# A change to a kernel

A Trainium2 kernel in Tile. Each change is traced through the code before it is run; then its result is given, and at the end why.

## The inputs

From the reference program:

~~~python
D_MODEL = 4096
BATCH = 1
SEQ = 256
DEPTH = 1
PLE_DIM = 256
EPS = 1e-6
NEG_INF = -1e30
MLA_HEADS = 16
Q_LORA = 1024
KV_LORA = 512
QK_NOPE = 128
QK_ROPE = 64
V_HEAD = 128
MLA_WIDTH = MLA_HEADS * V_HEAD
ROPE_THETA = 10000.0
Q_BLOCK = 128
DIL_HEADS = 16
DIL_HEAD_DIM = 128
DIL_WIDTH = DIL_HEADS * DIL_HEAD_DIM
DIL_PATTERNS = ((128, 1), (512, 4), (2048, 16))
ALIBI_MAX_BIAS = 8.0
MIX_WIDTH = MLA_WIDTH + DIL_WIDTH
IN_SPLITS = (Q_LORA, KV_LORA, QK_ROPE, MLA_WIDTH, DIL_WIDTH, DIL_WIDTH, DIL_WIDTH, DIL_WIDTH)
IN_WIDTH = sum(IN_SPLITS)
kernel_name = 'hybrid_mla_dilated_encoder_layer'
_drawn_inputs = setup_inputs
def setup_inputs(seed: int = 0) -> dict:
    key = jax.random.key(seed)
    ks = jax.random.split(key, 16)
    def dense(k, shape):
        return jax.random.normal(k, shape, jnp.float32) * shape[-2] ** -0.5
    def gain(k, shape):
        return 1.0 + 0.1 * jax.random.normal(k, shape, jnp.float32)
    return {
        'x': jax.random.normal(ks[0], (BATCH, SEQ, D_MODEL), jnp.float32),
        'p': jax.random.normal(ks[1], (DEPTH, BATCH, SEQ, PLE_DIM), jnp.float32),
        'positions': jnp.broadcast_to(jnp.arange(SEQ, dtype=jnp.int32)[None, :], (BATCH, SEQ)),
        'g_mix': gain(ks[2], (DEPTH, D_MODEL)),
        'w_in': dense(ks[3], (DEPTH, D_MODEL, IN_WIDTH)),
        'g_q_latent': gain(ks[4], (DEPTH, Q_LORA)),
        'w_uq': dense(ks[5], (DEPTH, Q_LORA, MLA_HEADS * (QK_NOPE + QK_ROPE))),
        'g_kv_latent': gain(ks[6], (DEPTH, KV_LORA)),
        'w_ukv': dense(ks[7], (DEPTH, KV_LORA, MLA_HEADS * (QK_NOPE + V_HEAD))),
        'g_out_mla': gain(ks[8], (DEPTH, MLA_WIDTH)),
        'g_out_dil': gain(ks[9], (DEPTH, DIL_WIDTH)),
        'w_out': dense(ks[10], (DEPTH, MIX_WIDTH, D_MODEL)),
        'w_ple': dense(ks[11], (DEPTH, PLE_DIM, D_MODEL)),
        'g_ple': gain(ks[12], (DEPTH, D_MODEL)),
        'w_ple_gate': dense(ks[13], (DEPTH, D_MODEL, D_MODEL)),
        'g_final': gain(ks[14], (D_MODEL,)),
    }
def setup_inputs(seed=0):
    import zlib
    import numpy as np
    out = dict(_drawn_inputs(seed))
    spreads = {}
    factors = {'g_ple': 3.513}
    for name, (base, spread) in spreads.items():
        noise = np.random.default_rng([zlib.crc32(name.encode()), seed]).standard_normal(out[name].shape)
        drawn = base * np.exp(spread * noise) if base else spread * noise
        out[name] = jnp.asarray(drawn.astype(out[name].dtype))
    for name, factor in factors.items():
        out[name] = (out[name] * factor).astype(out[name].dtype)
    return out
~~~

## The kernel

This version passes the check below. Parts that the changes do not touch are left out, as marked.

~~~python
import math
from contextlib import ExitStack
import numpy as np
import concourse.bass as bass
import concourse.tile as tile
from concourse import mybir
from concourse.masks import make_identity
from concourse._compat import with_exitstack
F32 = mybir.dt.float32
F32R = mybir.dt.float32r
I32 = mybir.dt.int32
AF = mybir.ActivationFunctionType
ALU = mybir.AluOpType
AX = mybir.AxisListType
P = 128
S = 256
NT = S // P
DM = 4096
HEADS = 16
Q_LORA, KV_LORA, NOPE, ROPE, HD = 1024, 512, 128, 64, 128
WIDTH = HEADS * HD
# ... lines 22 to 25 left out
OFF_GA = Q_LORA + KV_LORA + ROPE
OFF_Q, OFF_K, OFF_V, OFF_GB = (OFF_GA + i * WIDTH for i in range(1, 5))
# ... lines 28 to 30 left out
def constants():
    half = ROPE // 2
# ... lines 33 to 55 left out
        self.free = dict.fromkeys(self.SEEN, 0.0)
# ... lines 57 to 60 left out
    def made(self, tile_, tag, bufs=1):
# ... lines 62 to 67 left out
    def ready(self, tag, bufs=1):
# ... lines 69 to 73 left out
        lo = ap.offset % stride
        return ap.name, lo, lo + 1 + sum((n - 1) * abs(s) for s, n in list(ap.ap)[1:])
    def after(self, ap, engine, read, alone):
        name, lo, hi = self.place(ap)
# ... lines 78 to 85 left out
        name, lo, hi = self.place(ap)
# ... lines 87 to 95 left out
        at = self.free[engine]
# ... lines 97 to 100 left out
        self.free[engine] = at + us
# ... lines 102 to 112 left out
class Metered:
    def __init__(self, engine, key, clock):
        self.engine, self.key, self.clock = engine, key, clock
    def __getattr__(self, op):
        do = getattr(self.engine, op)
        def emit(out, *rest, **named):
# ... lines 119 to 123 left out
            key = self.key
# ... lines 125 to 136 left out
            elif key == "dve":
                half = op == "tensor_scalar" and not any(a.space == bass.MemoryType.PSUM for a in [out, *ins])
# ... lines 139 to 147 left out
        for name, key in (("vector", "dve"), ("scalar", "act"), ("tensor", "pe"), ("gpsimd", "pool"), ("sync", "sp")):
            setattr(self, name, Metered(getattr(nc, name), key, clock))
WP = ["wp"] * 3
# ... lines 151 to 154 left out
class Chunk:
    def __init__(self, src, nk, n, lhs, banks, done, needs=lambda j: (), per=2, ts=(0, 1), keep=None):
        self.src, self.nk, self.n, self.lhs, self.banks = src, nk, n, lhs, banks
        self.done, self.needs, self.per, self.ts, self.keep = done, needs, per, ts, keep
        self.ps, self.ring, self.ring_id, self.row = None, WP, None, lambda j: j
@with_exitstack
def encoder_layer(ctx: ExitStack, tc: tile.TileContext, x, p, positions, g_mix, w_in, g_q_latent, w_uq,
# ... lines 162 to 166 left out
    w_in, w_uq, w_ukv, w_out, w_ple, w_ple_gate = (w[0] for w in (w_in, w_uq, w_ukv, w_out, w_ple, w_ple_gate))
    cp = ctx.enter_context(tc.tile_pool(name="cp", bufs=1))
    wp = ctx.enter_context(tc.tile_pool(name="wp", bufs=3))
    sp = ctx.enter_context(tc.tile_pool(name="sp", bufs=1))
# ... lines 171 to 173 left out
    def slot(tag, shape, dtype=F32):
        names[tag] = names.get(tag, 0) + 1
        return clock.made(sp.tile([P, *shape], dtype, tag=tag, name=f"{tag}_{names[tag]}"), tag)
    def bank(tag, shape, bufs=1):
        names[tag] = names.get(tag, 0) + 1
        return clock.made(pp.tile([P, *shape], F32, tag=tag, name=f"{tag}_{names[tag]}", bufs=bufs), tag, bufs)
# ... lines 180 to 185 left out
    def split(hi, lo, src, scale=None):
# ... lines 187 to 192 left out
    def split_rows(hi, lo, src, scale):
        n = src.shape[1]
        for k in range(n):
            nc.scalar.activation(hi[:, k], src[:, k], AF.Copy, scale=scale[:, k:k + 1])
        for k in range(n):
            nc.vector.scalar_tensor_tensor(lo[:, k], src[:, k], scale[:, k:k + 1], plain(hi[:, k]), op0=ALU.mult,
                                           op1=ALU.subtract)
    def mm(ps, a, b, start, stop):
        (ah, al), (bh, bl) = a, b
        nc.tensor.matmul(ps, ah, bh, start=start, stop=False)
        nc.tensor.matmul(ps, ah, bl, start=False, stop=False)
        nc.tensor.matmul(ps, al, bh, start=False, stop=stop)
    ident = cp.tile([P, P], F32, name="ident")
# ... lines 206 to 210 left out
    def stat(n):
        lo = taken[0]
        taken[0] += n
        assert taken[0] <= 128
        return st[:, lo:lo + n]
# ... lines 216 to 219 left out
    G, at = {"mix": gT[:, :32]}, 0
    for key, g, n in rows:
        nc.gpsimd.dma_start(gains[at:at + n, 1, :], g[0].rearrange("(k p) -> k p", p=P))
        G[key] = gT[:, 32 + at:32 + at + n]
# ... lines 224 to 230 left out
    def turn_gains(i, at, n):
        tag = yield from turned()
        tp = bank(tag, [2 * S])
# ... lines 234 to 237 left out
    cc = cp.tile([P, NT, ROPE], F32, name="cc")
    ss = cp.tile([P, NT, ROPE], F32, name="ss")
    def rotary_tables():
        half = ROPE // 2
# ... lines 242 to 269 left out
    def rsqrt_mean(dst, total, n):
        w = dst.shape[1]
        a, t = rs_a[:, :w], rs_b[:, :w]
        nc.vector.tensor_scalar(a, total, 1.0 / n, EPS, op0=ALU.mult, op1=ALU.add)
        bits = dst.bitcast(I32)
        nc.vector.tensor_scalar(bits, a.bitcast(I32), 1, None, op0=ALU.logical_shift_right)
        nc.vector.tensor_scalar(bits, bits, -1.0, float(0x5F3759DF), op0=ALU.mult, op1=ALU.add)
        for _ in range(3):
            yield
            nc.vector.scalar_tensor_tensor(t, dst, -0.5, dst, op0=ALU.mult, op1=ALU.mult)
            nc.vector.tensor_tensor(t, t, a, op=ALU.mult)
            nc.vector.scalar_tensor_tensor(dst, t, 1.5, dst, op0=ALU.add, op1=ALU.mult)
    class Flags(set):
        at = {}
        def add(self, name):
            self.at[name] = clock.stage
            set.add(self, name)
    flags, urgent, waiting, running = Flags(), [], [], []
# ... lines 288 to 291 left out
        while any(t in locks for t in tags):
            yield
        locks.update(tags)
        at = max(clock.ready(t) for t in tags)
        yield Late(at) if tags[0] in ("s", "o") else at
    def give(*tags):
        locks.difference_update(tags)
    def turned():
        while True:
            open_ = [t for t in turns if t not in locks]
            if open_:
                tag = min(open_, key=clock.ready)
                locks.add(tag)
                yield Late(clock.ready(tag))
                return tag
            yield
    def awaited(*names):
        while not all(n in flags for n in names):
            yield
        yield max(flags.at[n] for n in names)
# ... lines 312 to 314 left out
    def spawn(task, later=False, first=False):
        urgent.append(task)
        due[task] = 0.0
        if later:
            lazy.add(task)
        if first:
            hot.add(task)
# ... lines 322 to 354 left out
    junk = cp.tile([P, 512], F32, name="junk")
# ... lines 356 to 358 left out
    def load_x(i):
        xs[i] = slot(f"T{i % 4}", [NT, 512])
# ... lines 361 to 365 left out
    def x_turn(b, tps):
        for k in range(2):
            for t in range(NT):
                c = (2 * (b % 2) + k) * P
                nc.tensor.transpose(tps[k][:, t * P:(t + 1) * P], xs[b // 2][:, t, c:c + P], ident)
    def x_square(b):
        i, o = divmod(b, 2)
        nc.scalar.activation(xjunk[:, o], xs[i][:, o], AF.Square, accum_out=sq[:, o, i:i + 1])
    def x_bank(b):
        tp = turn_bank([2, S])
        x_turn(b, (tp[:, 0], tp[:, 1]))
        kts = slice(2 * b, 2 * b + 2)
        at = slice(2 * b % 8, 2 * b % 8 + 2)
        split_rows(*(q[:, at] for q in xT[b // 4]), tp, G["mix"][:, kts])
        x_square(b)
        flags.add(("x", b))
    rx, rxq, rxh = stat(NT), stat(NT), stat(NT)
    def x_stats():
        tot = stat(NT)
        nc.vector.tensor_reduce(tot, sq, axis=AX.X, op=ALU.add)
        yield from rsqrt_mean(rx, tot, DM)
        nc.vector.tensor_scalar(rxq, rx, HD ** -0.5, None, op0=ALU.mult)
        nc.vector.tensor_scalar(rxh, rx, 0.5, None, op0=ALU.mult)
        flags.add("rx")
    def lhs_x(kt):
        return tuple(q[:, kt % 8] for q in xT[kt // 8])
# ... lines 392 to 462 stand in the diff
            tp = bank(tag, [2, S])
            for t in range(NT):
                nc.tensor.transpose(tp[:, 0, t * P:(t + 1) * P], rk[:, t].rearrange("p d r -> p (d r)"), ident)
# ... lines 466 to 473 stand in the diff
        if dil:
            tag = yield from turned()
            tp = bank(tag, [4, P])
            for t in range(NT):
                nc.tensor.transpose(tp[:, t], q_src(t), ident)
                nc.tensor.transpose(tp[:, NT + t], k_src(t), ident)
            flags.add(("took", dil, h))
            yield
            yield from take(f"T{h % 2}")
            qk = slot(f"T{h % 2}", [2, 4 * P], F32R)
            split(qk[:, 0], qk[:, 1], tp.rearrange("p a b -> p (a b)"))
            give(tag)
# ... lines 486 to 491 left out
        yield from take(at_s)
        s = bank(at_s, [NT, S])
# ... lines 494 to 501 left out
        flags.add(("scored", dil, h))
        if dil:
            give(f"T{h % 2}")
# ... lines 505 to 509 left out
        if not dil:
            nc.vector.tensor_reduce(nmax, s, axis=AX.X, op=ALU.max, negate=True)
            nc.vector.tensor_tensor(nmax, nmax, rqs, op=ALU.mult)
            for t in range(NT):
                nc.scalar.activation(e[:, t], s[:, t], AF.Exp, bias=nmax[:, t:t + 1], scale=rqs[:, t:t + 1],
                                     accum_out=l[:, t:t + 1])
            give(at_s)
        else:
            flat = "p a b -> p (a b)"
            nc.vector.scalar_tensor_tensor(e.rearrange(flat), E["d"][:, 0].rearrange(flat), -SLOPES[h],
                                           s.rearrange(flat), op0=ALU.mult, op1=ALU.add)
            give(at_s)
# ... lines 522 to 526 left out
            for t in range(NT):
                nc.vector.scalar_tensor_tensor(e[:, t], e[:, t], 1.0, E["d"][:, 1, t], op0=ALU.mult,
                                               op1=ALU.mult, accum_out=l[:, t:t + 1])
            nc.vector.reciprocal(rl, l)
        yield
        if not dil:
            nc.vector.reciprocal(rl, l)
        for t in range(NT):
            if dil:
                nc.scalar.activation(e[:, t], e[:, t], AF.Copy, scale=rl[:, t:t + 1])
# ... lines 537 to 539 left out
        tag = yield from turned()
        tp = bank(tag, [NT, S])
        for k in range(NT):
            for t in range(NT):
                nc.tensor.transpose(tp[:, k, t * P:(t + 1) * P], e[:, t, k * P:(k + 1) * P], ident)
        give(("e", i))
        yield
        yield from take(f"T{2 + h % 2}")
        pt = slot(f"T{2 + h % 2}", [2, NT, S], F32R)
# ... lines 549 to 555 stand in the diff
        while h and ("head", dil, h - 1) not in flags:
            yield
        yield from take(at_o)
        o = bank(at_o, [S])
        for k in range(NT):
            mm(o, v(k), tuple(pt[:, i, k] for i in range(2)), k == 0, k == NT - 1)
        give(f"T{2 + h % 2}")
        yield
        nc.scalar.activation(y, by_token(o) if dil else o, AF.Copy)
        sq = junk[:, S * i:S * (i + 1)] if h else acc
        nc.scalar.activation(sq, o, AF.Square)
        if h:
# ... lines 568 to 573 stand in the diff
        return y[h // 8][:, h % 8]
    HEADS_RING = WP + ["Ah1", "Al1"]
    def head_unit(name, load, product, tags, done):
        held, ps = [], []
        def step(j):
            box = []
            def get():
                box.append(clock.made(wp.tile([P, 2, Q], F32, tag="raw", name=f"raw_{name}_{j}", bufs=RAW), "raw", RAW))
                load(box[0], j)
            def run(hi, lo):
                held.append((hi, lo))
                if j == 0:
                    ps.extend(bank(tag, [2, S]) for tag in tags)
                    locks.update(tags)
                else:
                    product(held, ps)
            new = Step(get, lambda hi, lo: split(hi, lo, box[0]), run, ["latents"], 1, 48 * 0.119 * j)
# ... lines 591 to 596 left out
    def query_unit(i, tag):
        src = w_uq.rearrange("k (h c) -> k h c", c=NOPE + ROPE)
        def load(r, j):
            for h in range(2):
                nc.sync.dma_start(r.rearrange("p a (b c) -> p (a b) c", c=2 * NOPE)[:, :, h * NOPE:(h + 1) * NOPE],
                                  src[4 * P * j:4 * P * (j + 1), 2 * i + h, :NOPE].rearrange("(k p) c -> p k c", p=P))
        def product(held, ps):
            for h in range(2):
                for kt in range(8):
                    w = [q.rearrange("p a (b c) -> p (a b) c", c=2 * NOPE)[:, kt % 4, h * NOPE:(h + 1) * NOPE]
                         for q in held[kt // 4]]
                    mm(ps[0][:, h], w, [q[:, kt] for q in cT["q"]], kt == 0, kt == 7)
                    tick()
        def done(ps):
            while i > 1 and not all(("scored", 0, 2 * i - 3 - n) in flags for n in range(2)):
                yield
            if i == 0:
                E["q"], E["k"] = (slot(b, [2, 2, 2, S], F32R) for b in ("Ah2", "Al2"))
                E["t"] = slot("T4", [2, NT, S])
                E["v"] = slot("B1", [2, 2, NT, 2 * HD], F32R)
                for j in range(2):
                    ya[j] = slot(("Ah3", "Al3")[j], [8, S])
            q = E["q"][:, i % 2]
            split(q[:, 0], q[:, 1], ps[0])
            give(tag)
            flags.add(("uq", i))
            yield
        return head_unit(f"q{i}", load, product, [tag], done)
# ... lines 625 to 660 left out
    def turn_steps(n, tags):
        ps = {}
# ... lines 663 to 666 left out
                box.append(clock.made(wp.tile([P, 2, Q], F32, tag="raw", name=f"raw_r{n}_{j}", bufs=RAW), "raw", RAW))
# ... lines 668 to 688 left out
        def done():
            half = ROPE // 2
            for t in range(NT):
                turn = [a[:, t].unsqueeze(1).to_broadcast([P, 8, a.shape[-1]]) for a in (ss[:, :, :half], ss[:, :, half:], cc)]
                part = slot("T6", [2, 8, ROPE])
                own, other = part[:, 0], part[:, 1]
# ... lines 695 to 701 left out
                for j in range(2):
# ... lines 703 to 707 left out
                    tp = bank(tag, [4, P])
# ... lines 709 to 720 left out
    def y_stats(dil):
        while not all(("head", dil, h) in flags for h in range(HEADS)):
            yield
        yield from awaited(("head", dil, HEADS - 1))
        tag = yield from turned()
        tp = bank(tag, [2 * S])
# ... lines 727 to 733 left out
    def gate_rest(dil, c, u):
        while ("ry", dil) not in flags or (c and ("turned", dil, c - 1) not in flags):
            yield
        yield from awaited(("ry", dil))
# ... lines 738 to 740 left out
        for b in range(2):
            w = u[:, :, S * b:S * (b + 1)]
            tag = yield from turned()
            tp = bank(tag, [2, S])
# ... lines 745 to 758 left out
    def gate_mid(tags, blk, after=()):
        def task():
            while not all(f in flags for f in after):
                yield
            if len(tags) == 2:
                e = [slot(b, [NT, Q]) for b in tags]
            else:
                both = slot(tags[0], [2, NT, Q])
                e = [both[:, 0], both[:, 1]]
            blk.e, ps = e, blk.ps
            nc.scalar.activation(e[0][:, 0], ps["M1"], AF.Copy)
            for d, a, b in (((1, 1), (0, 0), "M6"), ((1, 0), (1, 1), "M5"), ((0, 1), (1, 1), "M7"),
                            ((1, 1), (0, 1), "M5")):
                nc.vector.tensor_tensor(e[d[0]][:, d[1]], e[a[0]][:, a[1]], ps[b], op=ALU.add)
            flags.add(("mid", blk.key))
            yield
        return task
    def gate_done(dil, c, blk, temps):
        def task():
            e, ps = blk.e, blk.ps
            for t, h, m in QUARTERS:
                nc.vector.tensor_tensor(e[h][:, t], e[h][:, t], ps[m], op=ALU.add)
            yield
            w = temps()
            for h in range(3):
                for t in range(NT):
                    if h:
                        nc.vector.scalar_tensor_tensor(e[h - 1][:, t], w[t], 1.0, e[h - 1][:, t], op0=ALU.add,
                                                       op1=ALU.mult)
                    if h < 2:
                        nc.scalar.activation(w[t], e[h][:, t], AF.Tanh, scale=rxh[:, t:t + 1])
                yield
            for h in range(2):
                spawn(gate_rest(dil, c + h, e[h]))
        return task
    Y_TAGS = "Ah0", "Al0", "B5", "Ah1", "Ah2", "Al2", "B1", "B0"
    def split_y(cs):
        for c in cs:
            while c == 3 and "spare" not in flags:
                yield
            while (("gated", 0, c - 4) if c > 3 else "x dead") not in flags:
# ... lines 800 to 802 left out
            for b in range(2):
                yield
                hi, lo = (q[:, 2 * b:2 * b + 2] for q in yT[c])
                if c > 3:
                    at = 4 * (c % 2) + 2 * b
                    split(hi, lo, ya[(c - 4) // 2][:, at:at + 2])
                else:
                    src = D["q", c // 2][c % 2][:, :, S * b:S * (b + 1)].rearrange("p t (h c) -> p h t c", h=2)
                    split(*(q.rearrange("p h (t c) -> p h t c", t=NT) for q in (hi, lo)), src)
# ... lines 812 to 818 stand in the diff
        return d_cols("q", h)
    def d_mid(key, blk):
        def task():
            tags = D_TAGS[key]
            if len(tags) == 2:
                d = [slot(b, [NT, 512]) for b in tags]
            else:
                both = slot(tags[0], [2, NT, 512])
                d = [both[:, 0], both[:, 1]]
            D[key] = d
            if key == ("v", 1):
                E["d"] = slot("T5", [2, NT, S])
                nc.gpsimd.dma_start(E["d"], c_dist)
            ps = blk.ps
            yield from awaited("rx")
            sc = [(rxq if key[0] == "q" else rx)[:, t:t + 1] for t in range(NT)]
            def add(h, t, m, old):
                nc.vector.scalar_tensor_tensor(d[h][:, t], ps[m], sc[t], old, op0=ALU.mult, op1=ALU.add)
            for t in range(NT):
                nc.scalar.activation(d[0][:, t], ps["M1"], AF.Copy, scale=sc[t])
            for t in range(NT):
                add(1, t, "M6", d[0][:, t])
            add(0, 1, "M7", d[1][:, 1])
            add(1, 0, "M5", d[1][:, 0])
            add(1, 1, "M5", d[0][:, 1])
            flags.add(("mid", key))
            yield
        return task
    def d_done(key, blk):
        def task():
            d = D[key]
            sc = [(rxq if key[0] == "q" else rx)[:, t:t + 1] for t in range(NT)]
# ... lines 851 to 863 stand in the diff
    x1T = {}
    r1h, r2 = stat(NT), stat(NT)
    def lhs_y(kt):
        return tuple(q[:, kt % 4] for q in yT[kt // 4])
    def load_res(c):
        before = {1: ("y_sums", 5), 6: ("pe", 1), 7: ("scored", 0, HEADS - 1)}.get(c)
        while not (before in flags if before else all(("head", 0, h) in flags for h in range(HEADS))):
            yield
        x1[c] = slot(f"T{c}", [NT, 512])
# ... lines 873 to 875 left out
    X1_TAGS = "Ah3", "Al3", ("B7a", "B7b"), "B4", "B6", "Al1", "B2", "B3"
# ... lines 877 to 884 left out
    def x1_turn(c):
        while c == 7 and ("x1_sums", FAST - 1) not in flags:
            yield
        hi, lo = x1_piece(c)
        for b in range(2):
            tag = yield from turned()
            tp = bank(tag, [2, S])
            for k in range(2):
                for t in range(NT):
                    col = (2 * b + k) * P
                    nc.tensor.transpose(tp[:, k, t * P:(t + 1) * P], x1[c][:, t, col:col + P], ident)
# ... lines 896 to 900 left out
        if c == 7:
            tot = stat(NT)
# ... lines 903 to 906 left out
    def half_o(c):
        def task(ps):
            yield from awaited(("res", c))
# ... lines 910 to 925 left out
    class Step:
        banks, holds = (), ()
# ... lines 928 to 932 left out
    Q = 512
    class Block:
# ... lines 935 to 957 left out
            r = clock.made(wp.tile([P, 2, Q], F32, tag="raw", name=f"raw_{kt}", bufs=RAW), "raw", RAW)
            nc.sync.dma_start(r.rearrange("p a b -> p (a b)"), self.w[kt * P:(kt + 1) * P, :])
            return r
        def plain_step(self, kt):
            box, first_ = [], self.late and kt == 16
            def run(hi, lo):
                a = [tuple(q[:, t * P:(t + 1) * P] for q in self.lhs(kt)) for t in range(NT)]
                order = ("M2", 0, 0), ("X", 1, 1), ("M3", 0, 1), ("M4", 1, 0)
                if first_:
                    order = order[0], order[3], order[1], order[2]
# ... lines 968 to 977 left out
        def fast_steps(self, j):
            r, T = [], []
            (A11, A21), (A12, A22) = [[lambda k=k, t=t: tuple(q[:, t * P:(t + 1) * P] for q in self.lhs(k))
                                       for t in range(NT)] for k in (2 * j, 2 * j + 1)]
            S = lambda n: (lambda: self.sums[j][n])
            def sub(dst, a, b):
                nc.vector.tensor_tensor(dst, a, b, op=ALU.subtract)
            def split1(hi, lo):
                if isinstance(self.tmp, tuple):
                    T.extend(slot(b, [2, Q]) for b in self.tmp)
                else:
                    both = slot(self.tmp, [4, Q])
                    T.extend((both[:, :2], both[:, 2:]))
                sub(T[0][:, 0], r[0][:, 1], r[0][:, 0])
                sub(T[0][:, 1], r[0][:, 1], r[1][:, 1])
                split(hi[:, 0], lo[:, 0], r[0][:, 0])
            def split2(hi, lo):
                nc.scalar.activation(hi, r[1], AF.Copy)
                sub(T[1][:, 0], r[1][:, 1], T[0][:, 0])
                sub(T[1][:, 1], r[1][:, 0], T[1][:, 0])
                nc.vector.tensor_tensor(lo, r[1], plain(hi), op=ALU.subtract)
            def run(*which):
                def go(hi, lo):
                    for i, (m, a) in enumerate(which):
# ... lines 1002 to 1004 left out
            more = [*needs, *self.turn_needs]
            return [
                self.step("M1", tuple(lambda k=k: r.append(self.load(k)) for k in (2 * j, 2 * j + 1)), split1, run(("M1", A11)), needs, 1, 0.69),
                self.step("M2 M3", None, split2, run(("M2", A12), ("M3", S(3))), needs, 1, 1.37),
                self.step("M5 M7", None, lambda hi, lo: split(hi, lo, T[0]), run(("M5", S(0)), ("M7", S(2))), more, 0, 1.37),
                self.step("M6 M4", None, lambda hi, lo: split(hi, lo, T[1]), run(("M6", S(1)), ("M4", A22)), more, 0, 1.37),
            ]
    def add_sums(n, pair, dst, tmp, name, out, free=lambda j: True):
        def task():
            def two(op, d, a, b):
                nc.vector.tensor_tensor(d, a, b, op=op)
            if isinstance(tmp, tuple):
                w = [slot(b, [8, P]) for b in tmp]
            else:
                both = slot(tmp, [2, 8, P])
                w = [both[:, 0], both[:, 1]]
            for j in range(n):
                while not free(j):
                    yield
                a, u = w[j % len(w)][:, :4], w[j % len(w)][:, 4:]
                hi, lo = (q.rearrange("p k (t c) -> p (k t) c", t=NT) for q in pair(j))
                two(ALU.add, a, plain(hi), plain(lo))
                two(ALU.add, u[:, 0], a[:, 1], a[:, 3])
                two(ALU.subtract, u[:, 1], u[:, 0], a[:, 0])
                two(ALU.subtract, u[:, 2], a[:, 1], a[:, 0])
                two(ALU.subtract, u[:, 3], a[:, 2], u[:, 1])
                yield
                d = dst(j)
                split(d[:, 0], d[:, 1], u)
                out[j] = [(d[:, 0, i], d[:, 1, i]) for i in range(4)]
                flags.add((name, j))
                yield
        return task()
    y_s, zy = {}, {}
    WIDE_O = 3
    def zy_dst(j):
        if j % 2 == 0:
            both = slot(("B6", "B2", "B3")[j // 2], [2, 2, 4, P], F32R)
            zy[j], zy[j + 1] = both[:, 0], both[:, 1]
        return zy[j]
    def y_sums():
        while not {("yT", 3), ("pe", 1)} <= flags:
            yield
        yield from add_sums(6, lambda j: [q[:, 2 * (j % 2):2 * (j % 2) + 2] for q in yT[j // 2]], zy_dst, ("T1",),
                            "y_sums", y_s, lambda j: j < 2 or ("uq", 7) in flags)
    def out_mid(k, blk):
        def task():
            ps, u = blk.ps, slot("Q0", [Q])
            x11, x21, x12, x22 = (x1[2 * k + h][:, t] for h in range(2) for t in range(NT))
            def add(d, a, b):
                nc.vector.tensor_tensor(d, a, b, op=ALU.add)
            nc.scalar.activation(u, ps["M1"], AF.Copy)
# ... lines 1057 to 1084 left out
    FAST, WIDE = 7, 3
# ... lines 1086 to 1109 left out
        ps = {}
# ... lines 1111 to 1113 left out
                box.append(clock.made(wp.tile([P, 2, Q], F32, tag="raw", name=f"raw_e{kt}", bufs=RAW), "raw", RAW))
# ... lines 1115 to 1162 left out
    def load_p():
# ... lines 1164 to 1170 left out
        tp = bank(tag, [2, S])
# ... lines 1172 to 1189 left out
    def done_g(c, ts=(0, 1)):
        lo, n = blocks[c]
        def task(ps):
# ... lines 1193 to 1205 left out
            for t in ts:
# ... lines 1207 to 1210 left out
                else:
                    nc.vector.scalar_tensor_tensor(u, xc, 1.0, xc, op0=ALU.mult, op1=ALU.mult,
                                                   accum_out=ss2[:, t, 8:9])
# ... lines 1214 to 1251 left out
    steps = []
    def add(ch, lo=0, hi=None):
        steps.extend((ch, j) for j in range(lo, ch.nk // ch.per if hi is None else hi))
    def cols(w, lo, n):
        return w[:, lo:lo + n]
# ... lines 1257 to 1260 left out
    def spread(n, lead, trail, extra=()):
        rest = 32 - 2 * n - lead - trail
        order, debt, k = ["c"] * lead, 0.0, 0
# ... lines 1264 to 1273 left out
        order += ["c"] * trail
        for at in extra:
            order.insert(at, "e")
        return order
    def lay(blk, order, mid, done, ple=None):
        last = max(i for i, o in enumerate(order) if o == "f")
        n = order.count("f") // 4
        fast = (x for j in range(n) for x in blk.fast_steps(j))
        rest = list(range(2 * n, 16)) + list(range(16, 32))
        if blk.late:
            rest = rest[16 - 2 * n:] + rest[:16 - 2 * n]
        plain_ = (x for kt in rest for x in blk.plain_step(kt))
        for i, kind in enumerate(order):
            new = {"f": lambda: [next(fast)], "c": lambda: [next(plain_)], "e": lambda: ple}[kind]()
            if i == last:
                new[-1].after, new[-1].mid = mid, True
            if i == len(order) - 1:
                new[-1].after = done
            for x in new:
                x.ring, x.ring_id = blk.ring, blk
            steps.extend(new)
        return len(steps) - len(order) + last
    def hook(at, f):
        hooks.setdefault(at, []).append(f)
    def only(*tags):
        def go():
            turns[:] = tags
        return go
    X_BANKS = "m0", "m1", "m2", "m3", "s", "o", "t0", "t1"
    G_BANKS = "m2", "m3", "s", "o", "m0", "m1", "t0", "t1"
# ... lines 1304 to 1310 stand in the diff
    x_s, x_s2, z = {}, {}, {}
    def xz_dst(j):
        if j > 3:
            return slot(f"T{j - 4}", [2, 4, P], F32R)
        if j % 2 == 0:
            both = slot(("B2", "B3")[j // 2], [2, 2, 4, P], F32R)
            z[j], z[j + 1] = both[:, 0], both[:, 1]
        return z[j]
    def x_sums():
        return add_sums(max(FAST_QKV), x_pair, xz_dst, "B1", "x_sums", x_s,
                        lambda j: ("x", j if j < 4 else 7) in flags)
# ... lines 1322 to 1328 stand in the diff
    hook(6, lambda: [*turn_gains(1, 32, n_rows)])
    hook(8, lambda: spawn(x_sums(), True))
    hook(17, lambda: spawn(x_stats()))
    hook(24, lambda: spawn(rotary_tables()))
    for n, key in enumerate((key, i) for i in range(2) for key in "qkv"):
        off = {"q": OFF_Q, "k": OFF_K, "v": OFF_V}[key[0]] + 1024 * key[1]
        order = spread(FAST_QKV[n], LEAD_QKV[n], (3, 2, 2, 2, 2, 5)[n])
        blk = Block(w_in[:, off:off + 1024], lhs_x, x_s, "x_sums", order, lambda kt: (), (X_BANKS, Y_BANKS)[n % 2],
                    ("T5", "T6"), WP + ["B4", "B6", "B0", "B1", ("T4", "T7")])
        blk.late = n == 0
        start = len(steps)
        mid_step = lay(blk, order, d_mid(key, blk), d_done(key, blk))
        if n == 0:
            opening = blk
            for x_ in steps[:16]:
                x_.ring = WP
        for at, tag in ((2, "B0"), (3, "B6"), (4, "B4"), (5, "B1")):
            allow(blk, tag, lambda i, at=at, n=n, tag=tag, end=mid_step: (n < at or n == at and i < end) and (
                tag != "B1" or ("x_sums", max(FAST_QKV) - 1) in flags))
# ... lines 1348 to 1368 stand in the diff
    hook(len(steps) + 2, lambda: spawn(y_sums(), True))
    for tag, n in (("Ah1", 32), ("Al1", 44)):
        allow("heads", tag, lambda i, end=len(steps) + n: "x dead" in flags and i < end)
    around = ["m2", "m3", "m0", "m1"]
    def next_banks(n):
        got = around[:n]
# ... lines 1375 to 1381 stand in the diff
        if i == 5:
            hook(len(steps), lambda: flags.add("spare"))
    hook(len(steps), lambda: spawn(y_stats(0)))
    hook(len(steps), lambda: spawn(split_y(range(4, 8))))
    def half_chunk(c, rows, banks, done):
        return Chunk(w_out[2048 * rows:2048 * (rows + 1), 512 * c:512 * (c + 1)], 16, 512,
                     lambda kt: lhs_y(kt + 16 * (1 - rows)), banks, done, lambda j: [("yT", j // 2 + 4 * (1 - rows))])
    for c in (6, 7):
        hook(len(steps) + 4, lambda c=c: spawn(load_res(c)))
        ch = half_chunk(c, 1, ("m2", "m3") if c == 6 else ("m0", "m1"), half_o(c))
# ... lines 1392 to 1394 left out
    for k in range(WIDE_O):
        if k:
            hook(len(steps), only(*(("s", "o"), ("t0", "t1"))[k - 1]))
        for h in range(2):
            hook(len(steps) + 6 + 8 * h, lambda c=2 * k + h: spawn(load_res(c)))
        order = spread(FAST_O[k], LEAD_O[k], 4)
        blk = Block(w_out[:, 1024 * k:1024 * (k + 1)], lhs_y, y_s, "y_sums", order, lambda kt: [("yT", kt // 4)],
                    (G_BANKS, H_BANKS)[k % 2], "B4" if k < 2 else "Al1",
                    WP + (["Ah3", "Al3", ("B7a", "B7b")], [("B7a", "B7b")], ["B3"])[k])
        blk.row = lambda kt: (kt + 16) % 32
        if k == 0:
            blk.fast_needs = [("gated", 0, c) for c in range(4)]
            blk.holds = blk.fast_needs
        else:
            blk.turn_needs = [("x1T", 2 * k - 2), ("x1T", 2 * k - 1)]
        lay(blk, order, out_mid(k, blk), out_done(k, blk))
        end = len(steps) - 1
# ... lines 1412 to 1418 stand in the diff
        hook(len(steps), only("t0", "t1"))
        if c == 6:
            hook(len(steps), lambda: spawn(x1_sums()))
        else:
            hook(len(steps) + 3, lambda: spawn(load_p()))
        add(half_chunk(c, 0, ("m0", "m1") if c == 6 else ("m2", "m3"), done_o(c)))
    out_end = len(steps)
    kept = [("B1",), ("Al2",), ("B0",), ("Ah2",), ("Ah1",)]
    stay = []
    def embed(c, lo, n, tags):
        return Chunk(cols(w_ple, lo, n), 2, n, lambda kt: (pT[0][:, 0, kt], pT[0][:, 1, kt]), tags, done_p(c),
                     lambda j: ["pT", ("wide", WIDE - 1)])
    for k in range(WIDE):
        order = spread(FAST, 6, 4, (-1,))
        blk = Block(w_ple_gate[:, 1024 * k:1024 * (k + 1)], lhs_x1, x1_s, "x1_sums", order,
                    lambda kt: [("x1T", kt // 4)], LAST[k], "Ah2", WP + ["Al2", "B0"])
        for tag in ("Al2", "B0"):
            allow(blk, tag, lambda i: ran[0] >= out_end - 1)
        blk.fast_needs = [("x1T", c) for c in range(8)]
        blk.turn_needs = [("wide", k - 1)] if k else []
        lay(blk, order, wide_mid(k, blk), wide_done(k, blk), wide_ple(k))
    wide_end = len(steps)
    for n, c in enumerate((0, 1, 2, 3, 6, 4, 5, 7)):
        hook(wide_end + 2 + 2 * n, lambda c=c: load_g(c))
        if c < 2 * WIDE:
            hook(wide_end + 7 + 2 * n, lambda c=c: spawn(late_gain(c), True))
    tail_banks = {6: (("m0", "m1"), ("t0", "t1")), 7: (("s", "m3"), ("m2", "o")), 8: (("m0", "m1"), ("t0", "t1"))}
    for c, (lo, n) in enumerate(blocks):
        if c < 2 * WIDE:
            continue
        w, per = cols(w_ple_gate, lo, n), 1024 // n
        small = embed(c, lo, n, tail_banks[c][1])
        def gate(done, **k):
            return Chunk(w, 32, n, lhs_x1, tail_banks[c][0], done,
                         lambda j, per=per: [("x1T", kt // 4) for kt in range(per * j, per * (j + 1))], per=per, **k)
        if c < 8:
            g = gate(done_g(c))
            half = 12 // per
# ... lines 1457 to 1471 left out
    raw, halves = {}, {}
# ... lines 1473 to 1485 left out
            raw[i] = clock.made(wp.tile([P, ch.per, ch.n], F32, tag="raw", name=f"raw{i}", bufs=RAW), "raw", RAW)
# ... lines 1487 to 1521 left out
    steps = [Old(i, *x) if isinstance(x, tuple) else x for i, x in enumerate(steps)]
# ... lines 1523 to 1536 left out
            return tuple(clock.made(wp.tile([P, *shape], F32R, tag=q, name=f"{q}{i}", bufs=RING), q, RING) for q in ("hi", "lo"))
# ... lines 1538 to 1542 left out
    fetched, held, converted = [0], [0], [0]
# ... lines 1544 to 1561 left out
        if not all(f in flags for f in st.holds):
# ... lines 1563 to 1566 left out
        hi, lo = got
# ... lines 1568 to 1620 left out
        while not all(f in flags for f in step.needs) or any(b in locks for b in step.banks) or i not in halves:
# ... lines 1622 to 1635 left out
    while urgent or running or waiting:
# ... lines 1637 to 1652 left out
~~~

## The check

Each version is built for the chip and then run in the instruction-level simulator with its race detector on. The run must end, and the outputs must be finite and agree with the reference within bounds. A version can fail by a data race, a semaphore race, a deadlock, NaN or inf, wrong values, a read of memory that it has not written, or a refusal by the build. The simulator fills memory that was never written with NaN and refuses most reads of bytes that still belong to an earlier tile. Tile gives a tile its slot at its first write; tiles of one tag take their slots in the order in which the code first writes them, while other ready work may be reordered; a deadlock over slots is found when the kernel is built.

## Change 1, to the kernel above

~~~diff
--- before.py
+++ after.py
@@ -392,71 +392,49 @@
     rq, rqs, rkv = stat(NT), stat(NT), stat(NT)
     cT = {}
     T7 = {}
-    sums = stat(NT * 6).rearrange("p (c t) -> p c t", t=NT)
-    C_COLS = (0, 384), (384, 384), (768, 384), (1152, 448)
-    def done_a(i):
+    sums = stat(NT * 4).rearrange("p (c t) -> p c t", t=NT)
+    C_COLS = (Q_LORA, S), (Q_LORA + S, S + ROPE)
+    def done_kv(i):
         def task(ps):
             n = C_COLS[i][1]
-            while i and ("cT", i - 1) not in flags:
-                yield
             if i == 0:
-                cT["q"] = slot("B2", [8, S], F32R), slot("B3", [8, S], F32R)
-            c = slot("T7", [NT, n])
-            parts = {2: ((0, 256, 2), (256, 384, 3)), 3: ((0, 384, 4),)}.get(i, ((0, 384, i),))
+                T7["c"] = E["w"][:, 1].rearrange("p (t c) -> p t c", t=NT), slot("T7", [NT, S + ROPE])
+            c = T7["c"][i]
             for t in range(NT):
                 sc = rx[:, t:t + 1]
                 if t:
                     nc.vector.tensor_scalar(c[:, t], ps[t], sc, None, op0=ALU.mult)
                 else:
                     nc.scalar.activation(c[:, t], ps[t], AF.Copy, scale=sc)
-                for lo, hi, k in parts:
-                    nc.scalar.activation(ps[t][:, lo:hi], ps[t][:, lo:hi], AF.Square, scale=sc,
-                                         accum_out=sums[:, k, t:t + 1])
-                yield
             give(*ps.tags)
-            while i > 1 and ("head", 1, HEADS // 2 - 1) not in flags:
-                yield
-            if i == 2:
-                kv = slot("B0", [2, 4, S], F32R)
-                cT["kv"] = kv[:, 0], kv[:, 1]
-                T7["held"] = slot("B7a", [4, HD])
-                for t in range(NT):
-                    nc.scalar.activation(T7["held"][:, t], c[:, t, 256:384], AF.Copy)
-            held = T7.get("held")
-            if i == 3:
-                rk, half = slot("B7b", [NT, 2, ROPE]), ROPE // 2
-                own, other = held[:, 2, :].rearrange("p (t r) -> p t r", t=NT), held[:, 3, :].rearrange("p (t r) -> p t r", t=NT)
-                nc.vector.tensor_tensor(own, c[:, :, 384:], cc, op=ALU.mult)
-                nc.vector.tensor_tensor(other[..., :half], c[:, :, 384 + half:], ss[:, :, :half], op=ALU.mult)
-                nc.vector.tensor_tensor(other[..., half:], c[:, :, 384:384 + half], ss[:, :, half:], op=ALU.mult)
-                nc.vector.tensor_tensor(rk, *(a.unsqueeze(2).to_broadcast([P, NT, 2, ROPE]) for a in (own, other)), op=ALU.add)
-                tot = stat(2 * NT).rearrange("p (a t) -> p a t", a=2)
-                nc.vector.tensor_tensor(tot[:, 1], sums[:, 3], sums[:, 4], op=ALU.add)
-                yield from rsqrt_mean(rkv, tot[:, 1], KV_LORA)
-                for t in range(NT):
-                    nc.scalar.activation(c[:, t, :384], c[:, t, :384], AF.Copy, scale=rkv[:, t:t + 1])
-                    nc.vector.tensor_scalar(held[:, t], held[:, t], rkv[:, t:t + 1], None, op0=ALU.mult)
-                yield
-            def block(t, k):
-                return held[:, t] if k < 0 else c[:, t, k * P:(k + 1) * P]
-            for lo, key, o, m in {0: ((0, "q", 0, 2), (2, "q", 2, 1)), 1: ((0, "q", 3, 2), (2, "q", 5, 1)),
-                                  2: ((0, "q", 6, 2),), 3: ((-1, "kv", 0, 2), (1, "kv", 2, 2))}[i]:
-                tag = yield from turned()
-                tp = bank(tag, [2, S])
-                for k in range(m):
-                    for t in range(NT):
-                        nc.tensor.transpose(tp[:, k, t * P:(t + 1) * P], block(t, lo + k), ident)
-                yield
-                split_rows(*(q[:, o:o + m] for q in cT[key]), tp[:, :m], G[key][:, o:o + m])
-                give(tag)
-                yield
-            flags.add(("cT", i))
-            if i < 3:
+            yield
+            waste = slot("B2", [S])
+            for t in range(NT):
+                nc.scalar.activation(waste, c[:, t, :S], AF.Square, accum_out=sums[:, 2 + i, t:t + 1])
+            yield
+            if i == 0:
                 return
-            nc.vector.tensor_tensor(tot[:, 0], sums[:, 0], sums[:, 1], op=ALU.add)
-            nc.vector.tensor_tensor(tot[:, 0], tot[:, 0], sums[:, 2], op=ALU.add)
-            yield from rsqrt_mean(rq, tot[:, 0], Q_LORA)
-            nc.vector.tensor_scalar(rqs, rq, (NOPE + ROPE) ** -0.5, None, op0=ALU.mult)
+            while ("head", 1, HEADS // 2 - 1) not in flags:
+                yield
+            yield from awaited(("head", 1, HEADS // 2 - 1))
+            kv = slot("B0", [2, 4, S], F32R)
+            cT["kv"] = kv[:, 0], kv[:, 1]
+            rk, half = slot("B7b", [NT, 2, ROPE]), ROPE // 2
+            parts = slot("B7a", [2, NT, ROPE])
+            own, other = parts[:, 0], parts[:, 1]
+            nc.vector.tensor_tensor(own, c[:, :, S:], cc, op=ALU.mult)
+            nc.vector.tensor_tensor(other[..., :half], c[:, :, S + half:], ss[:, :, :half], op=ALU.mult)
+            nc.vector.tensor_tensor(other[..., half:], c[:, :, S:S + half], ss[:, :, half:], op=ALU.mult)
+            nc.vector.tensor_tensor(rk, *(a.unsqueeze(2).to_broadcast([P, NT, 2, ROPE]) for a in (own, other)), op=ALU.add)
+            tot = stat(NT)
+            nc.vector.tensor_tensor(tot, sums[:, 2], sums[:, 3], op=ALU.add)
+            yield from rsqrt_mean(rkv, tot, KV_LORA)
+            for t in range(NT):
+                for d in T7["c"]:
+                    nc.scalar.activation(d[:, t, :S], d[:, t, :S], AF.Copy, scale=rkv[:, t:t + 1])
+            yield
+            for j, d in enumerate(T7["c"]):
+                yield from turn_latents("kv", 2 * j, lambda t, k: d[:, t, k * P:(k + 1) * P])
             pe = slot("T7", [2, S], F32R)
             T7["pe"] = pe
             tag = yield from turned()
@@ -466,8 +444,32 @@
             yield
             split(pe[:, 0], pe[:, 1], tp[:, 0])
             give(tag)
-            flags.add("latents")
+            flags.add("kv")
         return task
+    def turn_latents(key, o, block):
+        tag = yield from turned()
+        tp = bank(tag, [2, S])
+        for k in range(2):
+            for t in range(NT):
+                nc.tensor.transpose(tp[:, k, t * P:(t + 1) * P], block(t, k), ident)
+        yield
+        split_rows(*(q[:, o:o + 2] for q in cT[key]), tp, G[key][:, o:o + 2])
+        give(tag)
+        yield
+    def latent_rest():
+        c = D["c", 0]
+        for h in range(2):
+            for t in range(NT):
+                nc.scalar.activation(junk, c[h][:, t], AF.Square, accum_out=sums[:, h, t:t + 1])
+        yield
+        tot = stat(NT)
+        nc.vector.tensor_tensor(tot, sums[:, 0], sums[:, 1], op=ALU.add)
+        yield from rsqrt_mean(rq, tot, Q_LORA)
+        nc.vector.tensor_scalar(rqs, rq, (NOPE + ROPE) ** -0.5, None, op0=ALU.mult)
+        cT["q"] = slot("B2", [8, S], F32R), slot("B3", [8, S], F32R)
+        for b in range(4):
+            yield from turn_latents("q", 2 * b, lambda t, k: c[b // 2][:, t, (2 * (b % 2) + k) * P:(2 * (b % 2) + k + 1) * P])
+        flags.add("latents")
     ya = [None, None]
     E = {"s": stat(2 * 3 * NT).rearrange("p (i a t) -> p i a t", i=2, a=3)}
     def attend(h, q_src, k_src, pe, v, y, dil):
@@ -549,7 +551,7 @@
         split(pt[:, 0], pt[:, 1], tp)
         give(tag)
         if dil:
-            vs = slot(("Q0", "T6")[h % 2], [2, NT, HD], F32R)
+            vs = dil_values(h)
             split(vs[:, 0], vs[:, 1], v)
             v = lambda kt: (vs[:, 0, kt], vs[:, 1, kt])
         yield
@@ -568,6 +570,10 @@
             nc.gpsimd.tensor_tensor(acc, acc, sq, op=ALU.add)
         give(at_o)
         flags.add(("head", dil, h))
+    def dil_values(h):
+        if h % 2 == 0:
+            return slot("Q0", [2, NT, HD], F32R)
+        return E["w"][:, 0].bitcast(F32R).rearrange("p (a t c) -> p a t c", a=2, t=NT)
     def by_token(a):
         return a.rearrange("p (t c) -> p t c", t=NT)
     def y_rows(y, h):
@@ -812,7 +818,7 @@
             flags.add(("yT", c))
     D = {}
     D_TAGS = {("q", 0): ("B5",), ("k", 0): ("B7a", "B7b"), ("v", 0): ("B0",),
-              ("q", 1): ("B6",), ("k", 1): ("B4",), ("v", 1): ("B1",)}
+              ("q", 1): ("B6",), ("k", 1): ("B4",), ("v", 1): ("B1",), ("c", 0): ("B7a", "B7b")}
     def d_cols(key, h):
         return D[key, h // 8][h // 4 % 2][:, :, h % 4 * HD:(h % 4 + 1) * HD]
     def yb_rows(h):
@@ -851,13 +857,15 @@
             for m, t, h in (("M2", 0, 0), ("X", 1, 1), ("M3", 0, 1), ("M4", 1, 0)):
                 nc.vector.scalar_tensor_tensor(d[h][:, t], blk.ps[m], sc[t], d[h][:, t], op0=ALU.mult, op1=ALU.add)
             if key == ("v", 1):
-                E["t"] = slot("T4", [2, NT, S])
+                E["t"], E["w"] = slot("T4", [2, NT, S]), slot("T6", [2, 2 * S])
                 for h in range(HEADS):
                     waiting.append((set(), attend(
                         h, lambda t, h=h: d_cols("q", h)[:, t], lambda t, h=h: d_cols("k", h)[:, t], None,
                         d_cols("v", h), yb_rows(h), True), 5.4 + 2.7 * (h % 2)))
                 spawn(y_stats(1))
             yield
+            if key[0] == "c":
+                yield from latent_rest()
         return task
     x1 = {}
     ss1, ss2 = (stat(NT * n).rearrange("p (t c) -> p t c", t=NT) for n in (8, 9))
@@ -1304,7 +1312,10 @@
     H_BANKS = "m0", "m1", "t0", "t1", "m2", "m3", "s", "o"
     Y_BANKS = "s", "o", "t0", "t1", "m0", "m1", "m2", "m3"
     FAST_QKV, LEAD_QKV = (3, 7, 8, 8, 8, 6), (18, 4, 4, 4, 4, 8)
-    FAST_G, LEAD_G = (4, 7, 7, 7), (14, 6, 6, 4)
+    FAST_G, LEAD_G = (4, 7, 7, 7, 7), (20, 6, 6, 6, 4)
+    LEAD_L = LEAD_G[0]
+    E_BANKS = "m2", "m3", "m0", "m1", "s", "o", "t0", "t1"
+    F_BANKS = "s", "o", "t0", "t1", "m2", "m3", "m0", "m1"
     FAST_O, LEAD_O = (6, 6, 4), (4, 5, 4)
     def x_pair(j):
         return [q[:, 2 * (j % 4):2 * (j % 4) + 2] for q in xT[j // 4]]
@@ -1322,7 +1333,7 @@
     def x_sums2():
         while not all(("head", 1, h) in flags for h in range(HEADS)):
             yield
-        yield from add_sums(max(FAST_G), x_pair, lambda j: slot(f"T{j}", [2, 4, P], F32R), "B1", "x_sums2", x_s2)
+        yield from add_sums(max(FAST_G), x_pair, lambda j: slot(f"T{j}", [2, 4, P], F32R), ("T4",), "x_sums2", x_s2)
     allowed = {}
     def allow(blk, tag, when):
         allowed[tag, blk] = when
@@ -1348,21 +1359,26 @@
         allow(blk, ("T4", "T7"), lambda i: "rotary" in flags)
     hook(len(steps) - 1, only("t0", "t1"))
     for i, (lo, n) in enumerate(C_COLS):
-        add(Chunk(cols(w_in, lo, n), 32, n, lhs_x, (("m2", "m3"), ("m0", "m1"))[i % 2], done_a(i)))
-    hook(len(steps) - 8, lambda: spawn(x_sums2(), True))
-    for n, (dil, half) in enumerate(((1, 0), (1, 1), (0, 0), (0, 1))):
-        hook(len(steps), only(*(("t0", "t1"), ("s", "o"))[n % 2]))
+        add(Chunk(cols(w_in, lo, n), 32, n, lhs_x, (("m2", "m3"), ("m0", "m1"))[i], done_kv(i), per=(4, 2)[i]))
+    hook(len(steps) + LEAD_L - 6, lambda: spawn(x_sums2(), True))
+    for n, (dil, half) in enumerate(((None, 0), (1, 0), (1, 1), (0, 0), (0, 1))):
+        hook(len(steps), only(*(("t0", "t1"), ("m0", "m1"))[n % 2]))
         order = spread(FAST_G[n], LEAD_G[n], 4)
-        blk = Block(cols(w_in, (OFF_GA, OFF_GB)[dil] + 1024 * half, 1024), lhs_x, x_s2, "x_sums2", order, lambda kt: (),
-                    (G_BANKS, H_BANKS)[n % 2], "B1", WP + ["B4"])
-        blk.key = "gate", n
-        blk.holds = [("x_sums2", max(FAST_G) - 1)] if n == 0 else ()
+        lo = {None: 0, 0: OFF_GA, 1: OFF_GB}[dil] + 1024 * half
+        blk = Block(cols(w_in, lo, 1024), lhs_x, x_s2, "x_sums2", order, lambda kt: (),
+                    (E_BANKS, F_BANKS)[n % 2], "B1", WP + ["B4"])
         blk.fast_needs = [("head", 1, h) for h in range(HEADS)]
-        blk.turn_needs = ["latents", *(("gated", 1, c) for c in range(min(4, 2 * n)))]
-        mid_step = lay(blk, order, gate_mid((("B7a", "B7b"), ("B4",))[n % 2], blk, [("gated", 1, c) for c in range(2 * n - 2)]),
-                       gate_done(dil, 2 * half, blk, lambda: [slot("Q0", [Q]), junk]))
+        if n == 0:
+            blk.holds = [("x_sums2", FAST_G[0] - 1)]
+            blk.turn_needs = ["kv"]
+            mid_step = lay(blk, order, d_mid(("c", 0), blk), d_done(("c", 0), blk))
+        else:
+            blk.key = "gate", n
+            blk.turn_needs = ["latents", *(("gated", 1, c) for c in range(min(4, 2 * n - 2)))]
+            mid_step = lay(blk, order, gate_mid((("B7a", "B7b"), ("B4",))[n % 2], blk, [("gated", 1, c) for c in range(2 * n - 4)]),
+                           gate_done(dil, 2 * half, blk, lambda: [slot("Q0", [Q]), junk]))
         allow(blk, "B4", lambda i, n=n, end=mid_step: ("head", 1, HEADS - 1) in flags and (
-            n == 0 or i < end and (n == 1 or ("gated", 1, 3) in flags)))
+            n == 0 or i < end and (n == 1 or (("gated", 0, 1) if n == 4 else ("gated", 1, 1)) in flags)))
     hook(len(steps), only("t0", "t1"))
     hook(len(steps), lambda: flags.add("x dead"))
     hook(len(steps) + 1, lambda: spawn(split_y(range(4)), True))
@@ -1375,7 +1391,7 @@
         around[:] = around[n:] + got
         return got
     for i in range(8):
-        steps.extend(query_unit(i, *next_banks(1)))
+        steps.extend(query_unit(i, *(next_banks(1) if i else ("s",))))
         if i in (0, 4):
             steps.extend(turn_steps(i // 4, next_banks(2)))
         steps.extend(key_unit(i, next_banks(2)))
@@ -1412,7 +1428,7 @@
         if k == 0:
             for tag in ("Ah3", "Al3"):
                 allow(blk, tag, lambda i, end=end: ("yT", 7) in flags and i < end)
-            allow(blk, ("B7a", "B7b"), lambda i: ("gated", 0, 1) in flags)
+            allow(blk, ("B7a", "B7b"), lambda i: ("gated", 0, 3) in flags)
         elif k == 1:
             allow(blk, ("B7a", "B7b"), lambda i, end=end: i < end)
     for c in (6, 7):
~~~

### Trace

1. Hunks in the diff's order.
 - Hunk 1: `done_a` becomes `done_kv`. There are now two latent chunks (256 and 320 columns), with `sums` at 4 columns. Tags touched: T7, B2 (`waste`), B0, B7a, B7b, and `E["w"]` on T6.
 - Hunk 2: `turn_latents` and `latent_rest` are new. They read `D["c", 0]`, write B2/B3 as `cT["q"]`, and set the flag "latents"; "kv" is a separate flag.
 - Hunks 3 and 4: the odd-head `vs` becomes a bitcast view of `E["w"][:, 0]`.
 - Hunk 5: D_TAGS gains ("c", 0) on B7a/B7b.
 - Hunk 6: `E["w"] = slot("T6", [2, 2 * S])`, and `latent_rest` is run from `d_done`.
 - Hunk 7: FAST_G and LEAD_G get five entries; E_BANKS and F_BANKS are new.
 - Hunk 8: the `tmp` of `x_sums2` moves from "B1" to ("T4",).
 - Hunk 9: five blocks instead of four, with changed holds, needs, turns and allows.
 - Hunk 10: `query_unit(0)` uses bank "s".
 - Hunk 11: B7 ring permission waits for ("gated", 0, 3).

2. `E["w"]` shapes. `[2, 512]` F32 is 4 KiB per partition. `[:, 0].bitcast(F32R)` has 512 elements, and `(a t c)` is 2·2·128 = 512. `[:, 1]` viewed as `p t c` is 2·256, which matches `c[:, t, :S]` for i = 0. For i = 1 the T7 tile has 320 columns: 256 latent and 64 rotary, with reads `c[:, :, S:]`, `S + half:` and `S:S + half`. All lie inside.

3. Can head 3 overwrite `vs` before head 1 has used it? Both use one tile now. Head 3 reaches `split(vs...)` only after `take(f"T{2 + h % 2}")`, that is T3. Head 1 gives T3 only after emitting its `mm` calls. The write after read is therefore in traced order, and Tile's tracking orders the rest.

4. `waste` on B2 and `cT["q"]` on B2. B2 earlier held `z[0]`, `z[1]`, read by the fast steps of the QKV blocks; the chunks come after those. `latent_rest` makes the new B2 tile after block 0 ends, and that block's fast steps need "kv", which `done_kv(1)` sets after its Squares. `waste` of i = 0 and of i = 1 are successive tiles, each a scratch never read. This closes.

5. B7a/B7b. `rk` and `parts` are written after head 7 of the dilated set, and `("k", 0)` also lives there. Are heads 8 to 15 reading `("k", 0)`? `D[key, h // 8]` makes them read ("k", 1) on B4, so ("k", 0) is finished. `d_mid(("c", 0))` makes new B7 tiles after the last fast step, and `blk.turn_needs = ["kv"]` gates steps 3 and 4 of each group; `rk` is transposed before "kv". The next B7 user is `gate_mid` of n = 2, whose `turn_needs` include "latents", set after the last read of `c[h]`. This closes.

6. B4. Block 1 keeps its result there (gates 1,0 and 1,1), and block 3 reuses it after `("gated", 1, c)` for c in range(2). The ring permission for n = 2 and 3 needs ("gated", 1, 1) and `i < end`; for n = 4, ("gated", 0, 1). Block 4 puts gates 0,2 and 0,3 in B7, and hunk 11 moved the B7 permission to ("gated", 0, 3) to match. Consistent.

7. Banks. E ends in t0, t1 and F in m0, m1, and `only(("t0","t1"), ("m0","m1"))` alternates the same way. After block 4 (E), `query_unit(0)` takes "s" rather than m2. The mapping of names to banks is in left-out lines, so no finding rests on it.

8. `x_sums2`: `add_sums(max(FAST_G), x_pair, lambda j: slot(f"T{j}", [2, 4, P], F32R), ("T4",), ...)`. Which tags do the destinations take? `max((4, 7, 7, 7, 7))` is 7, so j runs 0 to 6 and the destinations are T0, T1, T2, T3, T4, T5, T6. The scratch is a tuple, so `w = [slot(b, [8, P]) for b in tmp]` is a single tile of tag T4. Pool `sp` has `bufs=1`, so T4 is one slot. The old scratch, B1, was outside T0 to T6.

9. The loop by hand. The earlier T4 tile, `E["t"]`, belongs to the dilated heads, and `x_sums2` waits for all of them.
 - j = 0: `a = w[0][:, :4]` is written by `two(ALU.add, a, ...)`. That first write gives w the T4 slot. `u` follows, then `split` into T0.
 - j = 3: the same, into T3.
 - j = 4: `a` and `u` are written in w. Then `d = dst(4)` is `slot("T4", ...)`, and `split(d[:, 0], d[:, 1], u)` first writes d while reading `u`, which lies in w.
 - j = 5 and j = 6: `w[j % 1]` is w again, written and read.

 The first write of d needs the only T4 slot, held by w. The slot comes back only after every accessor of w, and the `split` that writes d is itself one, as are the instructions of j = 5 and 6. The write waits for a release that depends on that write.

10. Does a line avoid it? `free` is the default `lambda j: True`. The hold of block 0, `("x_sums2", FAST_G[0] - 1)`, is flag 3 and only delays that block; it does not stop the loop at 4. Blocks 1 to 4 read sums up to j = 6, so those trips are needed. Reordering ready work cannot help, since the instruction depends on itself through the slot.

11. T6 as j = 6's destination: it replaces `E["w"]`, whose half 1 is read by `done_kv(1)`. Whether that read is emitted first depends on task order in left-out lines; at worst this would be a second cycle of the same kind.

12. Weighing. The views, flags and B-tag handovers hold as traced. The T4 clash is certain on every schedule: scratch and fifth destination share one slot while the scratch is still live. It should surface as a slot deadlock when the kernel is built, before any value is computed. The T6 order is only a possible fault and of the same class. The forecast is a deadlock.

Verdict before the run: it deadlocks (chance of passing: 4 in 100).

### Result

The version deadlocked.

~~~text
DeadlockException: Deadlock detected!
Tile T4_40_6294 (needed by I-6295, InstActivation from kernel.py::144) is waiting for a slot of tag 'T4' of pool 'sp' (bufs=1); all of that tag's slots are held by T4_39_5954.
Tile raw_19_6304 (needed by I-6305, InstDMACopy from kernel.py::144) is waiting for a slot of tag 'raw' of pool 'wp' (bufs=4); all of that tag's slots are held by raw_15_6228, raw_16_6245, raw_17_6265, raw_18_6283.
If the tiles on a line above must be live at the same time, raise bufs= for their tag or give some of them another tag.
  line 1665, in kernel: with tile.TileContext(nc) as tc:
~~~

## Trying a fix

Steps 8 and 9 found this fault. T4_39_5954 is the scratch `w` of `x_sums2` in ("T4",), and T4_40_6294, first written by I-6295, is the destination of j = 4, with bufs=1. The four held `raw` tiles likely only queue behind it. Step 11's T6 order needs a guard too, and the scratch needs a free tag: B3.

~~~diff
--- before.py
+++ after.py
@@ -467,4 +467,6 @@
         yield from rsqrt_mean(rq, tot, Q_LORA)
         nc.vector.tensor_scalar(rqs, rq, (NOPE + ROPE) ** -0.5, None, op0=ALU.mult)
+        while ("x_sums2", max(FAST_G) - 1) not in flags:
+            yield
         cT["q"] = slot("B2", [8, S], F32R), slot("B3", [8, S], F32R)
         for b in range(4):
@@ -1334,5 +1336,6 @@
         while not all(("head", 1, h) in flags for h in range(HEADS)):
             yield
-        yield from add_sums(max(FAST_G), x_pair, lambda j: slot(f"T{j}", [2, 4, P], F32R), ("T4",), "x_sums2", x_s2)
+        yield from add_sums(max(FAST_G), x_pair, lambda j: slot(f"T{j}", [2, 4, P], F32R), ("B3",), "x_sums2", x_s2,
+                            lambda j: j < 6 or "kv" in flags)
     allowed = {}
     def allow(blk, tag, when):
~~~

B3 is 8 KiB per partition for `z`, whose readers end with the QKV blocks, so the 4 KiB scratch fits without growing the pool. The guard in `latent_rest` places `cT["q"]` after the last sum, and j = 6 takes T6 only after "kv", when `E["w"]` has been read. Neither wait depends on the other task's later work. The risk is a second fault in left-out task ordering or in the raw ring, which the first message may have hidden. Chance of passing: 77 in 100.

The patched version was refused by the build.

~~~text
DOES NOT COMPILE: [INTERNAL_ERROR] [NCC_INLA001] Unhandled exception with message: === BIR verification failed ===
Reason: Instruction output is consumed by FP32r matmult I-4654 but is not rounded to FP32r
Instruction: I-4719
Opcode: Activation
Instruction Source: (Activation: I-4719)Source Kernel "kernel:"File "kernel.py",line 144
Output index: 0
Argument AP:
Access Pattern: [[1024,128],[1,256]]
Offset: 512
Memory Location: {T6_42_4343}@SB<0,63232>(128x4096)#Internal DebugInfo: <T6_42_4343||[128, 2, 512]>
[cut]
~~~

### A second try, on top of the first

The slot deadlock is gone, and a second fault that it hid shows. I-4719, an Activation, writes 256 elements at offset 512 of T6_42_4343, shape [128, 2, 512]: that is `E["w"][:, 1]`, the plain F32 latents of `done_kv(0)`. The matmul I-4654 likely reads `E["w"][:, 0].bitcast(F32R)`, the odd head's `vs`, elements 0 to 511. The bytes do not overlap, yet the message, which is cut, ties the output to that consumer, so the rounding rule evidently goes by the tile. Step 2 checked shapes only. F32 latents and F32R values need separate tiles. Rounding the latents would cost precision, and T7 has 1024 elements against 512 + 640. B2 has room: 2 * S latents plus an S scratch, and it already held `waste`. T6 then serves `vs` alone during the dilated heads.

~~~diff
--- before.py
+++ after.py
@@ -399,5 +399,7 @@
             n = C_COLS[i][1]
             if i == 0:
-                T7["c"] = E["w"][:, 1].rearrange("p (t c) -> p t c", t=NT), slot("T7", [NT, S + ROPE])
+                both = slot("B2", [NT + 1, S])
+                T7["waste"] = both[:, NT]
+                T7["c"] = both[:, :NT], slot("T7", [NT, S + ROPE])
             c = T7["c"][i]
             for t in range(NT):
@@ -409,5 +411,5 @@
             give(*ps.tags)
             yield
-            waste = slot("B2", [S])
+            waste = T7["waste"]
             for t in range(NT):
                 nc.scalar.activation(waste, c[:, t, :S], AF.Square, accum_out=sums[:, 2 + i, t:t + 1])
@@ -574,7 +576,5 @@
         flags.add(("head", dil, h))
     def dil_values(h):
-        if h % 2 == 0:
-            return slot("Q0", [2, NT, HD], F32R)
-        return E["w"][:, 0].bitcast(F32R).rearrange("p (a t c) -> p a t c", a=2, t=NT)
+        return slot(("Q0", "T6")[h % 2], [2, NT, HD], F32R)
     def by_token(a):
         return a.rearrange("p (t c) -> p t c", t=NT)
@@ -860,5 +860,5 @@
                 nc.vector.scalar_tensor_tensor(d[h][:, t], blk.ps[m], sc[t], d[h][:, t], op0=ALU.mult, op1=ALU.add)
             if key == ("v", 1):
-                E["t"], E["w"] = slot("T4", [2, NT, S]), slot("T6", [2, 2 * S])
+                E["t"] = slot("T4", [2, NT, S])
                 for h in range(HEADS):
                     waiting.append((set(), attend(
~~~

No tile now mixes plain F32 writes with an F32R view. The B2 tile needs 3 KiB of its 8 KiB, follows the QKV blocks that read `z`, and is last read before "kv", which block 0 awaits before `cT["q"]` takes B2. Odd heads use T6 as the passing version did, and the sums begin only after all heads. What remains is an error in values or ordering that neither build reached, since the simulator has not yet run. Chance of passing: 80 in 100.

The patched version passed the check.

The run confirms both repairs together; the patched version was not run on a chip. The patch cures both faults: the scratch has a tag outside the destinations' tags, and F32 latents no longer share a tile with F32R values. It gives up the shared `E["w"]`. The wait `j < 6 or "kv" in flags` adds order no longer needed once T6 holds no latents, and could go. The absence of other B3 users rests partly on left-out lines, and no hunk was tested alone.

## Why change 1 failed

For the deadlock the rule is in the code and the message: pool `sp` has `bufs=1`, so a tag has one slot, and a tile cannot take it while an instruction that needs the new tile still reads the old one. Before the change the scratch was "B1", outside the destinations' tags.

The second fault has another rule, from the second message: an output consumed by an FP32r matmul has to be rounded to FP32r. The refused output and the likely consumed `vs` were disjoint halves of one tile, so the check appears to go by tile. Before the change odd heads took `vs` as an F32R tile of its own, and the latents were in F32 tiles on T7 and B7a, which kept the two kinds apart.

On a chip. The build stops while the instructions are being ordered, so no program exists and nothing reaches a chip.

The trace in hindsight. Steps 8 to 10 decided the deadlock, and their counts hold. Step 2 compared shapes but not dtypes, so it missed the second fault, and step 12's "The views, flags and B-tag handovers hold" fails for the views: the build refused `E["w"]` with plain F32 latents in one half and F32R values in the other. Step 4 is false in "that block's fast steps need "kv"": `turn_needs` enters only `more`, so of the four steps of a group only "M5 M7" and "M6 M4" need it, as step 5 says. Its conclusion stands, since `latent_rest` runs after the block and so after those steps. Step 7 is right to rest no finding on the left-out mapping of names to banks; the bank orders that it reads are printed. Step 11's T6 doubt is not settled by the runs: the first try guarded it, and the patched version removed `E["w"]`.

To carry over. When a loop's scratch moves to another tag, list every tag the loop's destinations take over all trips. A match in a one-slot pool deadlocks when Tile builds if the instruction that first writes the destination still reads the scratch. When two values come to share a tile, compare their dtypes as well as their shapes: plain F32 writes beside an F32R matmul operand can be refused even where the bytes are disjoint.
